# Scheduling of the hi/lo split of the merged output y on the Scalar and GpSimd engines, in the hybrid block kernel

A Trainium2 kernel in raw Bass, reviewed for correctness before it was run.

## The reference

~~~python
import jax, jax.numpy as jnp
from jax import lax
import numpy as np
D_MODEL = 1024
BATCH = 1
SEQ = 512
DEPTH = 2
CHUNK = 64
EPS = 1e-6
ROPE_THETA = 10000.0
MASK_VALUE = -1e30
A_HEADS = 8
A_KV_HEADS = 2
A_HEAD_DIM = 64
A_WIDTH = A_HEADS * A_HEAD_DIM
A_KV_WIDTH = A_KV_HEADS * A_HEAD_DIM
WINDOW = 128
WINDOW_CHUNKS = WINDOW // CHUNK
B_GROUPS = 8
B_GROUP_DIM = 64
B_WIDTH = B_GROUPS * B_GROUP_DIM
B_BLOCK = 128
C_HEADS = 4
C_KEY_DIM = 128
C_VAL_DIM = 128
C_WIDTH = C_HEADS * C_KEY_DIM
N_BRANCH = 3
BRANCH_WIDTH = 512
IN_SIZES = (A_WIDTH, A_KV_WIDTH, A_KV_WIDTH, A_WIDTH,
            B_WIDTH, B_WIDTH, B_WIDTH,
            C_WIDTH, C_WIDTH, C_WIDTH, C_WIDTH,
            N_BRANCH * D_MODEL)
IN_WIDTH = sum(IN_SIZES)
SPLIT_IDX = tuple(int(i) for i in np.cumsum(IN_SIZES)[:-1])
kernel_name = "hybrid_swa_gmlp_hgrn2_block"
def rmsnorm(x, g):
    x32 = x.astype(jnp.float32)
    y = x32 * lax.rsqrt(jnp.mean(x32 * x32, axis=-1, keepdims=True) + EPS)
    return y.astype(x.dtype) * g
def layernorm(x, g, b):
    x32 = x.astype(jnp.float32)
    mu = jnp.mean(x32, axis=-1, keepdims=True)
    var = jnp.mean(jnp.square(x32 - mu), axis=-1, keepdims=True)
    return ((x32 - mu) * lax.rsqrt(var + EPS)).astype(x.dtype) * g + b
def rope(x, positions):
    hd = x.shape[-1]
    inv_freq = ROPE_THETA ** (-jnp.arange(0, hd, 2, dtype=jnp.float32) / hd)
    ang = positions.astype(jnp.float32)[..., None] * inv_freq
    cos = jnp.cos(ang)[:, :, None, :]
    sin = jnp.sin(ang)[:, :, None, :]
    x32 = x.astype(jnp.float32)
    x1, x2 = x32[..., : hd // 2], x32[..., hd // 2:]
    out = jnp.concatenate([x1 * cos - x2 * sin, x2 * cos + x1 * sin], axis=-1)
    return out.astype(x.dtype)
def sliding_window_attention(q, k, v, sinks):
    b_, s_ = q.shape[0], q.shape[1]
    nc = s_ // CHUNK
    rep = A_HEADS // A_KV_HEADS
    qc = q.reshape(b_, nc, CHUNK, A_KV_HEADS, rep, A_HEAD_DIM)
    pad = ((0, 0), ((WINDOW_CHUNKS - 1) * CHUNK, 0), (0, 0), (0, 0))
    kc = jnp.pad(k, pad).reshape(b_, nc + WINDOW_CHUNKS - 1, CHUNK, A_KV_HEADS, A_HEAD_DIM)
    vc = jnp.pad(v, pad).reshape(b_, nc + WINDOW_CHUNKS - 1, CHUNK, A_KV_HEADS, A_HEAD_DIM)
    kb = jnp.concatenate([kc[:, j:j + nc] for j in range(WINDOW_CHUNKS)], axis=2)
    vb = jnp.concatenate([vc[:, j:j + nc] for j in range(WINDOW_CHUNKS)], axis=2)
    key_chunk = (jnp.arange(nc)[:, None] - (WINDOW_CHUNKS - 1)
                 + jnp.arange(WINDOW)[None, :] // CHUNK)
    valid = key_chunk >= 0
    s = jnp.einsum('bnqgrd,bnkgd->bngrqk', qc, kb).astype(jnp.float32) * (A_HEAD_DIM ** -0.5)
    s = jnp.where(valid[None, :, None, None, None, :], s, MASK_VALUE)
    sink = jnp.broadcast_to(sinks.astype(jnp.float32).reshape(1, 1, A_KV_HEADS, rep, 1, 1),
                            s.shape[:-1] + (1,))
    p = jax.nn.softmax(jnp.concatenate([s, sink], axis=-1), axis=-1)[..., :-1]
    o = jnp.einsum('bngrqk,bnkgd->bnqgrd', p.astype(v.dtype), vb)
    return o.reshape(b_, s_, A_WIDTH)
def spatial_gating(u, v, w_s, b_s, ln_g, ln_b):
    b_, s_ = u.shape[0], u.shape[1]
    nb = s_ // B_BLOCK
    v = layernorm(v, ln_g, ln_b)
    vb = v.reshape(b_, nb, B_BLOCK, B_GROUPS, B_GROUP_DIM)
    pos_chunk = jnp.arange(B_BLOCK) // CHUNK
    mask = pos_chunk[None, :] <= pos_chunk[:, None]
    w = jnp.where(mask[None], w_s, jnp.zeros_like(w_s))
    sv = jnp.einsum('gts,bnsgc->bntgc', w, vb) + b_s.T[None, None, :, :, None]
    return u * sv.reshape(b_, s_, B_WIDTH)
def hgrn2_chunkwise(q, k, v, logf):
    b_, s_, h, dk = q.shape
    dv = v.shape[-1]
    nc = s_ // CHUNK
    def to_chunks(t):
        return t.astype(jnp.float32).reshape(b_, nc, CHUNK, h, t.shape[-1]).transpose(1, 0, 3, 2, 4)
    qs, ks, vs, gs = to_chunks(q), to_chunks(k), to_chunks(v), to_chunks(logf)
    causal = jnp.tril(jnp.ones((CHUNK, CHUNK), dtype=bool))[:, :, None]
    def step(state, inp):
        qc, kc, vc, gc = inp
        bcum = jnp.cumsum(gc, axis=2)
        diff = bcum[:, :, :, None, :] - bcum[:, :, None, :, :]
        decay = jnp.where(causal, jnp.exp(jnp.where(causal, diff, 0.0)), 0.0)
        attn = jnp.sum(qc[:, :, :, None, :] * kc[:, :, None, :, :] * decay, axis=-1)
        o = (jnp.einsum('bhts,bhse->bhte', attn, vc)
             + jnp.einsum('bhtd,bhde->bhte', qc * jnp.exp(bcum), state))
        blast = bcum[:, :, -1:, :]
        new_state = (jnp.exp(blast)[:, :, 0, :, None] * state
                     + jnp.einsum('bhsd,bhse->bhde', kc * jnp.exp(blast - bcum), vc))
        return new_state, o
    s0 = jnp.zeros((b_, h, dk, dv), jnp.float32)
    _, o = lax.scan(step, s0, (qs, ks, vs, gs))
    return o.transpose(1, 0, 3, 2, 4).reshape(b_, s_, h, dv)
def setup_inputs(seed: int = 0) -> dict:
    key = jax.random.key(seed)
    ks = jax.random.split(key, 16)
    f32 = jnp.float32
    x = jax.random.normal(ks[0], (BATCH, SEQ, D_MODEL), f32)
    offsets = jax.random.randint(ks[1], (BATCH, 1), 0, 1024, dtype=jnp.int32)
    positions = (offsets + jnp.arange(SEQ, dtype=jnp.int32)[None, :]).astype(jnp.int32)
    w_in = jax.random.normal(ks[2], (DEPTH, D_MODEL, IN_WIDTH), f32) * D_MODEL ** -0.5
    b_merge = jax.random.normal(ks[3], (DEPTH, N_BRANCH, D_MODEL), f32) * 0.1
    w_branch = jax.random.normal(ks[4], (DEPTH, N_BRANCH, BRANCH_WIDTH, D_MODEL), f32) * BRANCH_WIDTH ** -0.5
    w_out = jax.random.normal(ks[5], (DEPTH, D_MODEL, D_MODEL), f32) * (0.5 * D_MODEL ** -0.5)
    norm_g = 1.0 + 0.05 * jax.random.normal(ks[6], (DEPTH, D_MODEL), f32)
    final_g = 1.0 + 0.05 * jax.random.normal(ks[7], (D_MODEL,), f32)
    attn_sinks = 0.5 * jax.random.normal(ks[8], (DEPTH, A_HEADS), f32)
    sp_w = jax.random.normal(ks[9], (DEPTH, B_GROUPS, B_BLOCK, B_BLOCK), f32) * (0.5 * B_BLOCK ** -0.5)
    sp_b = 1.0 + 0.1 * jax.random.normal(ks[10], (DEPTH, B_GROUPS, B_BLOCK), f32)
    sp_ln_g = 1.0 + 0.05 * jax.random.normal(ks[11], (DEPTH, B_WIDTH), f32)
    sp_ln_b = 0.05 * jax.random.normal(ks[12], (DEPTH, B_WIDTH), f32)
    hgrn_lb = jax.random.normal(ks[13], (DEPTH, C_WIDTH), f32)
    hgrn_norm_g = 1.0 + 0.05 * jax.random.normal(ks[14], (DEPTH, C_WIDTH), f32)
    return {"x": x, "positions": positions, "w_in": w_in, "b_merge": b_merge,
            "w_branch": w_branch, "w_out": w_out, "norm_g": norm_g, "final_g": final_g,
            "attn_sinks": attn_sinks, "sp_w": sp_w, "sp_b": sp_b, "sp_ln_g": sp_ln_g,
            "sp_ln_b": sp_ln_b, "hgrn_lb": hgrn_lb, "hgrn_norm_g": hgrn_norm_g}
def reference(x, positions, w_in, b_merge, w_branch, w_out, norm_g, final_g,
              attn_sinks, sp_w, sp_b, sp_ln_g, sp_ln_b, hgrn_lb, hgrn_norm_g):
    b_, s_ = x.shape[0], x.shape[1]
    lb_soft = jax.nn.softmax(hgrn_lb.astype(jnp.float32), axis=0)
    lower_bounds = jnp.cumsum(lb_soft, axis=0) - lb_soft[0]
    for l in range(DEPTH):
        h = rmsnorm(x, norm_g[l])
        proj = h @ w_in[l]
        (a_q, a_k, a_v, a_gate, b_u, b_v, b_gate,
         c_q, c_f, c_i, c_gate, merge) = jnp.split(proj, SPLIT_IDX, axis=-1)
        qa = rope(a_q.reshape(b_, s_, A_HEADS, A_HEAD_DIM), positions)
        ka = rope(a_k.reshape(b_, s_, A_KV_HEADS, A_HEAD_DIM), positions)
        va = a_v.reshape(b_, s_, A_KV_HEADS, A_HEAD_DIM)
        out_a = sliding_window_attention(qa, ka, va, attn_sinks[l]) * jax.nn.silu(a_gate)
        out_b = spatial_gating(jax.nn.gelu(b_u), jax.nn.gelu(b_v), sp_w[l], sp_b[l],
                               sp_ln_g[l], sp_ln_b[l]) * jax.nn.silu(b_gate)
        lb = jnp.clip(lower_bounds[l], 0.0, 1.0).reshape(C_HEADS, C_KEY_DIM)
        fr = c_f.reshape(b_, s_, C_HEADS, C_KEY_DIM).astype(jnp.float32)
        f = lb + (1.0 - lb) * jax.nn.sigmoid(fr)
        logf = jnp.log(f)
        kk = 1.0 - f
        oc = hgrn2_chunkwise(c_q.reshape(b_, s_, C_HEADS, C_KEY_DIM), kk,
                             c_i.reshape(b_, s_, C_HEADS, C_VAL_DIM), logf)
        oc = rmsnorm(oc, hgrn_norm_g[l].reshape(C_HEADS, C_VAL_DIM)).astype(x.dtype)
        out_c = oc.reshape(b_, s_, C_WIDTH) * jax.nn.silu(c_gate)
        branches = jnp.stack([out_a, out_b, out_c], axis=2)
        gates = jax.nn.sigmoid(merge.reshape(b_, s_, N_BRANCH, D_MODEL) + b_merge[l])
        mixed = jnp.einsum('bsnc,ncd->bsnd', branches, w_branch[l])
        y = jnp.sum(gates * mixed, axis=2) @ w_out[l]
        x = x + y
    return rmsnorm(x, final_g)
_drawn_inputs = setup_inputs
def setup_inputs(seed=0):
    import zlib
    import numpy as np
    out = dict(_drawn_inputs(seed))
    spreads = {}
    factors = {'b_merge': 5.188,
     'attn_sinks': 62.35,
     'sp_b': 3.819,
     'sp_ln_g': 21.896,
     'sp_ln_b': 22.33,
     'hgrn_norm_g': 5.009}
    for name, (base, spread) in spreads.items():
        noise = np.random.default_rng([zlib.crc32(name.encode()), seed]).standard_normal(out[name].shape)
        drawn = base * np.exp(spread * noise) if base else spread * noise
        out[name] = __import__('jax').numpy.asarray(drawn.astype(out[name].dtype))
    for name, factor in factors.items():
        out[name] = (out[name] * factor).astype(out[name].dtype)
    return out
~~~

## The kernel before

This version deadlocked:

~~~text
DeadlockException: Deadlock detected!
simulate(): machine quiescent with 45 timeline(s) still parked — deadlock:
  core 0 I-3314: parked on DeviceAcquire { device: Engine { engine: PE, component: WAIT_STAGE }, role: OTHER, parts: DeviceParts { mask: 65535, mode: 0 } }
  core 0 I-3314: parked on SemWait { wait: SyncWait { sync_type: semaphore, id: 161, ant_name: Some("y_lo"), wait_mode: sem_ge_imm, wait_value: Some(8), wait_reg: None }, receive_overhead_ns: 29 }
  core 0 I-3315: parked on DeviceAcquire { device: Engine { engine: PE, component: WAIT_STAGE }, role: OTHER, parts: DeviceParts { mask: 65535, mode: 0 } }
  core 0 I-3316: parked on DeviceAcquire { device: Engine { engine: PE, component: WAIT_STAGE }, role: OTHER, parts: DeviceParts { mask: 65535, mode: 0 } }
  core 0 I-3318: parked on DeviceAcquire { device: Engine { engine: PE, component: WAIT_STAGE }, role: OTHER, parts: DeviceParts { mask: 65535, mode: 0 } }
  core 0 I-3319: parked on DeviceAcquire { device: Engine { engine: PE, component: WAIT_STAGE }, role: OTHER, parts: DeviceParts { mask: 65535, mode: 0 } }
  core 0 I-3320: parked on DeviceAcquire { device: Engine { engine: PE, component: WAIT_STAGE }, role: OTHER, parts: DeviceParts { mask: 65535, mode: 0 } }
  core 0 I-3321: parked on DeviceAcquire { device: Engine { engine: PE, component: WAIT_STAGE }, role: OTHER, parts: DeviceParts { mask: 65535, mode: 0 } }
[cut]
~~~

Parts that the change does not touch are left out, as marked.

~~~python
from contextlib import ExitStack
import numpy as np
import concourse.bass as bass
from concourse import mybir
DEPTH, T, D = 2, 512, 1024
P = 128
KT = D // P
TB = T // P
A_HEADS, HD = 8, 64
EPS = 1e-6
ROPE_THETA = 10000.0
MASK_VALUE = -1e30
AQ, AK, AV, AG, BU, BV, BG, CQ, CF, CI, CG, MG = (
    int(v) for v in np.cumsum([0, 512, 128, 128, 512, 512, 512, 512, 512, 512, 512, 512]))
UC = 256
KB = 1024
UNITS = ([("q", 0), ("q", 1), ("kv", 0)]
         + [(k, p) for p in range(2) for k in ("cf", "cq", "ci")]
         + [("bv", 0), ("bv", 1), ("ag", 0), ("ag", 1), ("bu", 0), ("bu", 1)]
         + [("bg", 0), ("bg", 1), ("cg", 0), ("cg", 1)]
         + [(k, p * 3 + n) for p in range(4) for n in range(3) for k in ("merge", "mix")]
         + [("out", o) for o in range(4)])
NU = len(UNITS)
NJ = 2 * NU
FIRST = {}
for _u, (_k, _i) in enumerate(UNITS):
    FIRST[(_k, _i)] = 2 * _u
BY_VECTOR = ("cf", "mix", "out")
EVAC_NO, _c = [], {"a": 0, "v": 0}
# ... lines 30 to 33 left out
SG_JOBS = [n for n in range(NJ) if UNITS[n // 2][0] in ("ag", "bu", "bg", "cg")]
GATE_JOBS = [n for n in SG_JOBS if UNITS[n // 2][0] != "bu"]
BRANCH = {"ag": 0, "bg": 1, "cg": 2}
LEVELS = 7
DIAG = (12, 24)
NJP = 3
WB, RB = 2, 3
def constants():
# ... lines 42 to 58 left out
    c[:, o + P] = np.tile(freq, P // (HD // 2))
    return c
def build(nc, x, positions, w_in, b_merge, w_branch, w_out, norm_g, final_g, attn_sinks, sp_w, sp_b,
          sp_ln_g, sp_ln_b, hgrn_lb, hgrn_norm_g, consts, out):
    f32, f32r, i32 = mybir.dt.float32, mybir.dt.float32r, mybir.dt.int32
    ALU = mybir.AluOpType
    ACT = mybir.ActivationFunctionType
    AX = mybir.AxisListType.X
    SCALE = HD ** -0.5
    NC_ = consts.shape[1]
    ctx = ExitStack()
    with ctx:
# ... lines 71 to 77 left out
        XT = at("xT", [P, KT, T], region(16))
        HH = at("h_hi", [P, KT, T], r_hh := region(16), f32r)
        HL = at("h_lo", [P, KT, T], region(16), f32r)
        r_raw = region(8 * RB)
        RAW = at("w_raw", [P, RB, KT * UC], r_raw)
        WLO = at("w_lo", [P, RB, KT * UC], r_raw, f32r)
        WHI = at("w_hi", [P, WB, KT * UC], region(8 * WB), f32r)
        r_brh, r_brl = region(24), region(24)
        BRH = at("branch_hi", [P, 3, 4, T], r_brh, f32r)
        BRL = at("branch_lo", [P, 3, 4, T], r_brl, f32r)
        OX = at("branch_out", [P, 3, 4, T], r_brh)
        r_ob, r_oc3 = r_brh + 8 * KB, r_brh + 22 * KB
        SPW = at("sp_w_rows", [P, 8, P], r_ob)
        LNG = at("ln_g", [P, T], r_ob + 4 * KB)
        LNB = at("ln_b", [P, T], r_ob + 6 * KB)
        SPB = at("sp_b_rows", [2, 4, P], r_oc3)
        PR = at("probs", [P, 2, TB, P], r_brl)
        VA = at("v_a", [P, TB, P], r_brl + 4 * KB)
        KP = at("k_rot", [P, T], r_brl + 6 * KB)
        BC = [at(f"decay_cum{p}", [P, 2, T], r_brl + (8 + 8 * p) * KB) for p in range(2)]
        KK = [at(f"key_c{p}", [P, 2, T], r_brl + (12 + 8 * p) * KB) for p in range(2)]
        r_scr = region(40)
        YH = at("y_hi", [P, KT, T], r_scr, f32r)
        YL = at("y_lo", [P, KT, T], r_scr + 16 * KB, f32r)
        GM = at("merge_gate", [P, 2, 2, T], r_scr + 32 * KB)
        XTOK = at("x_tokens", [P, TB, D], r_scr)
        QP = at("q_rot", [P, 4, T], r_scr)
        GV = at("gelu_v", [P, TB, T], r_scr)
        PT = at("probsT", [P, 2, T], r_scr + 8 * KB)
        WT = at("sp_wT", [P, 8, P], r_scr + 8 * KB)
        QC = [at(f"query_c{p}", [P, 2, T], r_scr + (12 + 4 * p) * KB) for p in range(2)]
        VC = at("v_c", [P, TB, T], r_scr + 20 * KB)
        XL = [at(f"level_ops{b}", [P, 2 * T], r_scr + (28 + 4 * b) * KB) for b in range(2)]
        KHT = at("k_hatT", [P, 2, 3, P], r_scr + 36 * KB)
        VB = at("v_a_even", [P, TB, P], r_scr + 36 * KB)
        E = [at(f"decay{b}", [P, 2 * T], region(4)) for b in range(2)]
        SS = at("sum_sq", [P, T], r_e := base[0] - 8 * KB)
        RS = at("rstd", [P, T], r_e + 4 * KB)
        r_at = region(4)
        AT = at("attnT", [P, 2, T], r_at)
        R1 = at("rope_cos", [P, T], r_at)
        R2 = at("rope_sin", [P, T], r_at + 2 * KB)
        TP = at("product", [P, 2, T], r_at)
        ST = at("state", [P, 2, 3, P], region(3))
        r_sg = region(4)
        SG = at("gate", [P, 2, T], r_sg)
        QR = at("q_raw", [P, 2, T], r_sg)
        TT = at("full", [P, 2, T], region(4))
        CST = at("consts", [P, NC_], region(NC_ * 4 / KB))
        ONE = at("ones", [P, P], region(0.5))
        COS = at("cos", [P, T], region(2))
        SIN = at("sin", [P, T], region(2))
# ... lines 130 to 132 left out
        VL = small[:, 0:96].rearrange("p (l c) -> p l c", l=2)
        VC48 = small[:, 96:144]
        FG = small[:, 144:152]
        SK, NSK = small[:, 152:160], small[:, 160:168]
        MX = small[:, 168:172]
        NM = small[:, 172:180].rearrange("p (b t) -> p b t", b=2)
        SM = small[:, 180:188].rearrange("p (b t) -> p b t", b=2)
        ES = small[:, 188:196].rearrange("p (b t) -> p b t", b=2)
        DN = small[:, 196:200]
        RD = small[:, 200:204]
        BS = small[:, 204:228].rearrange("p (b s) -> p b s", b=4)
        MV = small[:, 228:236].rearrange("p (b s) -> p b s", b=4)
        RL = small[:, 236:240]
        EP = small[:, 240:241]
        PIH = small[:, 241:242]
        VR = at("vec_rows", [96, P], r_brl)
        LBT = at("lb_work", [P, 64], r_brl + 1 * KB)
        POSI = at("pos_int", [P, T], r_brh, i32)
        ANG = at("angle", [P, T], r_brh + 2 * KB)
        TRN = at("turns", [P, T], r_brh + 4 * KB)
        SH = at("sin_half", [P, T], r_brh + 6 * KB)
        CH = at("cos_half", [P, T], r_brh + 8 * KB)
        OUT = at("out_tokens", [P, TB, D], r_hh)
        ID = CST[:, 0:P]
        ROT = CST[:, P:2 * P]
        o_sel = 2 * P + 64 * LEVELS
        SEL = CST[0:2, o_sel:o_sel + P]
        FREQ = CST[:, o_sel + P:o_sel + P + 1]
# ... lines 161 to 165 left out
        PJ = [ctx.enter_context(nc.psum_tensor(f"pj{b}", [P, T], f32)) for b in range(NJP)]
        M = [ctx.enter_context(nc.psum_tensor(f"mx{b}", [P, T], f32)) for b in range(5)]
        def sem(name):
            return ctx.enter_context(nc.semaphore(name))
# ... lines 170 to 214 left out
        def unit_loads(layer, u):
# ... lines 216 to 219 left out
            if kind in ("q", "ag"):
                c0 = (AQ if kind == "q" else AG) + 2 * HD * i
                tiles = buf.rearrange("p k (j g d) -> p k g j d", j=2, g=2)
                return [(tiles[:, :, g, j, :], w(c0 + 4 * HD * g + HD * j, HD)) for g in range(2) for j in range(2)]
            if kind == "mix":
                p, n = divmod(i, 3)
                rows = w_branch[layer, n, :, p * UC:(p + 1) * UC]
# ... lines 227 to 237 left out
        def unit_size(u):
            return 4 * UC if UNITS[u][0] == "mix" else KT * UC
        RAW_IN, _n = [], [0] * RB
        for u in range(NU):
            kind, i = UNITS[u]
            _n[u % RB] += 16 * (4 if kind in ("q", "ag") else 2 if kind == "mix" and i % 3 == 0 else 1)
            RAW_IN.append(_n[u % RB])
        block = ctx.enter_context(nc.Block())
# ... lines 246 to 284 left out
        def _(pe):
# ... lines 286 to 298 left out
            def project(n):
# ... lines 300 to 320 left out
                ah, al, kn = HH, HL, KT
                if kind == "mix":
                    ah, al, kn = BRH[:, i % 3], BRL[:, i % 3], 4
                elif kind == "out":
                    ah, al = YH, YL
                for k in range(kn):
                    if n == 0:
                        pe.wait_ge(h_lo_pool, k + 1)
                    if kind == "mix" and k == 0 and i < 3 and t == 0:
                        pe.wait_ge(br_lo, 4 * (i + 1))
                    if n == FIRST[("out", 0)]:
                        pe.wait_ge(y_lo, k + 1)
                    wh, wl = (w[:, k, t * P:(t + 1) * P] for w in (hi, lo))
# ... lines 334 to 366 left out
            def attend(i):
                j, g = divmod(i, 2)
                pe.wait_ge(pT_evac, i + 1)
                pe.wait_ge(first_zero, 1)
                evacuated(pe, FIRST[("kv", 0)] + 1)
                if g == 0 and j >= 1:
                    pe.wait_ge(oa_evac, j)
# ... lines 374 to 381 left out
            def diagonal(p):
                evacuated(pe, FIRST[("cq", p)] + 1)
                pe.wait_ge(c_keys, p + 1)
                if p == 1:
# ... lines 386 to 408 left out
            def state_updates(p):
                pe.wait_ge(khT_evac, p + 1)
                evacuated(pe, FIRST[("ci", p)] + 1)
                for hh in range(2):
                    h = 2 * p + hh
# ... lines 414 to 440 left out
            def spatial(ct):
# ... lines 442 to 445 left out
                if ct == 3:
                    pe.wait_ge(gated, SG_JOBS.index(FIRST[("bu", 0)]) + 1)
                bank = M[ct % 3]
                pe.matmul(bank[:, :].rearrange("p (n t) -> p n t", t=P), SEL,
# ... lines 450 to 496 left out
        def _(act):
# ... lines 498 to 508 left out
            act.wait_ge(p_vec, 2)
            act.activation(SH[:, :], ANG[:, :], ACT.Sin)
            act.activation(CH[:, :], TRN[:, :], ACT.Sin, bias=PIH, scale=-1.0).then_inc(p_sin, 1)
            for k in range(KT):
                act.wait_ge(xT_evac, k + 1)
                if k >= 2:
                    act.wait_ge(p_ss, k - 1)
                act.activation(TP[:, k % 2, :], XT[:, k, :], ACT.Square).then_inc(p_sq, 1)
            def rsqrt(dst, src, scale):
                chained(act.activation(dst, src, ACT.Ln, bias=EP, scale=scale))
                return act.activation(dst, dst, ACT.Exp, scale=-0.5)
            def split_hi(u):
                n = unit_size(u)
                act.wait_ge(raw_in[u % RB], RAW_IN[u])
                if u >= WB:
                    act.wait_ge(pj_done, 2 * (u - WB) + 2)
                act.activation(WHI[:, u % WB, 0:n], RAW[:, u % RB, 0:n], ACT.Copy).then_inc(w_hi, 1)
            def evac(n):
                u, t = n // 2, n % 2
                kind, i = UNITS[u]
                src = PJ[n % NJP][:, :]
                done = act_evac
                if kind in BY_VECTOR:
                    return
                act.wait_ge(pj_done, n + 1)
                if kind == "q" or (kind == "kv" and t == 0):
                    if n >= 2:
                        act.wait_ge(rope_done, n - 1)
                    act.activation(QR[:, n % 2, :], src, ACT.Copy).then_inc(done, 1)
                elif kind == "kv":
                    v = src.rearrange("p (b c) -> p b c", b=TB)
                    act.activation(VB[0:64, :, :], v[0:64], ACT.Copy)
                    act.activation(VB[64:128, 1:TB, :], v[64:128, 0:TB - 1], ACT.Copy)
                    act.activation(VA[:, :, :], v, ACT.Copy).then_inc(done, 1)
                elif kind == "cq":
                    act.activation(QC[i][:, t, :], src, ACT.Copy).then_inc(done, 1)
                elif kind == "ci":
                    act.activation(VC[:, 2 * t:2 * t + 2, i * UC:(i + 1) * UC],
                                   src.rearrange("p (b c) -> p b c", b=2), ACT.Copy).then_inc(done, 1)
                elif kind == "bv":
                    if i == 0 and t == 0:
                        act.wait_ge(scores_done, A_HEADS)
                    act.activation(GV[:, 2 * t:2 * t + 2, i * UC:(i + 1) * UC],
                                   src.rearrange("p (b c) -> p b c", b=2), ACT.Gelu_apprx_tanh).then_inc(done, 1)
                elif kind in ("ag", "bg", "cg", "bu"):
                    s = SG_JOBS.index(n)
                    if s >= 2:
                        act.wait_ge(gated, s - 1)
                    fn = ACT.Gelu_apprx_tanh if kind == "bu" else ACT.Silu
                    act.activation(SG[:, s % 2, :], src, fn).then_inc(done, 1)
                else:
                    p, b = divmod(i, 3)
                    if i >= 2:
                        evacuated(act, FIRST[("mix", i - 2)] + 1)
                    c = 8 * b + 2 * p + t
                    act.activation(GM[:, i % 2, t, :], src, ACT.Sigmoid, bias=bm[:, c:c + 1]).then_inc(done, 1)
            def softmax_exp(i):
                head = i // 2 + 4 * (i % 2)
                act.wait_ge(negmax_ready, i + 1)
                if i >= 2:
                    act.wait_ge(pT_done, i - 1)
                for tb in range(TB):
                    act.activation(PR[:, i % 2, tb, :], M[0][:, tb * P:(tb + 1) * P], ACT.Exp,
                                   bias=NM[:, i % 2, tb:tb + 1], scale=SCALE, accum_out=SM[:, i % 2, tb:tb + 1])
                act.activation(ES[:, i % 2, :], NM[:, i % 2, :], ACT.Exp, bias=SK[:, head:head + 1])\
                   .then_inc(exp_done, 1)
            def probsT_out(i):
                act.wait_ge(pT_done, i + 1)
                if i >= 2:
                    act.wait_ge(pv_done, i - 1)
                act.activation(PT[:, i % 2, :], M[1][:, :], ACT.Copy).then_inc(pT_evac, 1)
            def forget(p):
                evacuated(act, FIRST[("cf", p)] + 1)
                act.activation(KK[p][:, :, :], BC[p][:, :, :], ACT.Sigmoid).then_inc(sig_ready, 1)
                act.wait_ge(sig_ready, p + 1)
                for hh in range(2):
                    h = 2 * p + hh
                    last = act.activation(BC[p][:, hh, :], KK[p][:, hh, :], ACT.Ln,
                                          bias=lb[:, h:h + 1], scale=oml[:, h:h + 1])
                last.then_inc(logf_ready, 1)
            def decay_exp(p, lev):
                act.wait_ge(diff_done, (LEVELS + 1) * p + lev + 1)
                act.activation(E[lev % 2][:, :], E[lev % 2][:, :], ACT.Exp).then_inc(decay_ready, 1)
            def block_exp(p):
                act.wait_ge(diff_done, (LEVELS + 1) * (p + 1))
                act.wait_ge(ops_ready, LEVELS * (p + 1))
                act.activation(E[1][:, 0:6 * P], E[1][:, 0:6 * P], ACT.Exp)
                act.activation(E[0][:, :], BC[p][:, :, :].rearrange("p h t -> p (h t)"), ACT.Exp)\
                   .then_inc(decay_ready, 1)
            def khatT_out(p):
                act.wait_ge(khT_done, p + 1)
                if p == 1:
                    act.wait_ge(upd_done, 1)
                for hh in range(2):
                    last = act.activation(KHT[:, hh, :, :], M[3 + hh][:, 0:3 * P].rearrange("p (c d) -> p c d", c=3),
                                          ACT.Copy)
                last.then_inc(khT_evac, 1)
            def recurrent_evac(p):
                act.wait_ge(oc_done, p + 1)
                for hh in range(2):
                    act.activation(OX[:, 2, 2 * p + hh, :], M[3 + hh][:, :], ACT.Copy)
                    last = act.activation(AT[:, hh, :], M[3 + hh][:, :], ACT.Square)
                last.then_inc(oc_evac, 1)
            def head_rstd(p):
                act.wait_ge(ocn_done, p + 1)
                for hh in range(2):
                    last = act.activation(AT[:, hh, :], M[3 + hh][:, :], ACT.Ln, bias=EP, scale=1.0 / P)
                chained(last)
                act.activation(AT[:, :, :], AT[:, :, :], ACT.Exp, scale=-0.5).then_inc(oc_rstd, 1)
            def spatialT_out():
                act.wait_ge(wT_done, 1)
                act.wait_ge(pv_done, A_HEADS)
                for b in range(2):
                    last = act.activation(WT[:, 4 * b:4 * b + 4, :],
                                          M[b][:, :].rearrange("p (g t) -> p g t", g=4), ACT.Copy)
                last.then_inc(wT_evac, 1)
            def ln_rsqrt():
                act.wait_ge(ln_stats, 1)
                rsqrt(RL, MV[:, :, 1], 1.0).then_inc(ln_rstd, 1)
            def branch_hi(n):
                gi = GATE_JOBS.index(n)
                act.wait_ge(gated, SG_JOBS.index(n) + 1)
                kind = UNITS[n // 2][0]
                ct = n - FIRST[(kind, 0)]
                act.activation(BRH[:, BRANCH[kind], ct, :], TT[:, gi % 2, :], ACT.Copy).then_inc(br_hi, 1)
            def y_high(m):
                act.wait_ge(y_full, m + 1)
                act.activation(YH[:, m, :], TT[:, m % 2, :], ACT.Copy).then_inc(y_hi, 1)
            def square_x(m):
                evacuated(act, FIRST[("out", 0)] + m)
                if m >= 2:
                    act.wait_ge(ss_added, m - 1)
                act.activation(TP[:, m % 2, :], XT[:, m, :], ACT.Square).then_inc(sq_ready, 1)
            phase = {n: [] for n in range(NJ + 4)}
            for i in range(A_HEADS):
                phase[10 + i].append((probsT_out, i))
                phase[8 + i].append((softmax_exp, i))
            for p, d in enumerate(DIAG):
                phase[FIRST[("cf", p)] + 2].append((forget, p))
                for lev in range(LEVELS):
                    phase[d - 1 + lev].append((decay_exp, p, lev))
                phase[d + LEVELS].append((block_exp, p))
                phase[d + LEVELS + 2].append((khatT_out, p))
                phase[d + LEVELS + 4].append((recurrent_evac, p))
                phase[d + LEVELS + 5].append((head_rstd, p))
            phase[19].append((spatialT_out,))
            phase[22].append((ln_rsqrt,))
            for n in GATE_JOBS:
                phase[n + 1].append((branch_hi, n))
            for m in range(KT):
                phase[FIRST[("mix", 3 * (m // 2) + 2)] + 2 + m % 2].append((y_high, m))
                phase[FIRST[("out", 0)] + m + 1].append((square_x, m))
            with act.Fori(0, DEPTH) as layer:
                steps[0] = 0
                act.wait_ge(norm_sum, 1)
                rsqrt(RS[:, :], M[4][:, :], 1.0 / D).then_inc(rstd_ready, 1)
                split_hi(0)
                for k in range(KT):
                    act.wait_ge(full_ready, k + 1)
                    act.activation(HH[:, k, :], TT[:, k % 2, :], ACT.Copy).then_inc(h_hi, 1)
                    if k == 3:
                        split_hi(1)
                act.wait_ge(side_in, 16 * 5)
                for n in range(NJ + 4):
                    if n > 0 and n % 2 == 0 and n // 2 + 1 < NU:
                        split_hi(n // 2 + 1)
                    for f, *a in phase[n]:
                        f(*a)
                    if n < NJ:
                        evac(n)
                act.drain().then_inc(layer_done, 1)
                act.wait_ge(layer_go, layer + 1)
            act.wait_ge(e_sum, 1)
            act.activation(RS[:, :], M[4][:, :], ACT.Ln, bias=EP, scale=1.0 / D).then_inc(p_act, 1)
            act.wait_ge(p_act, 1)
            act.activation(RS[:, :], RS[:, :], ACT.Exp, scale=-0.5).then_inc(e_rstd, 1)
            for n in range(2 * TB):
                tb, half = divmod(n, 2)
                act.wait_ge(e_tr, n + 1)
                act.activation(OUT[:, tb, half * T:(half + 1) * T], M[n % 4][:, :], ACT.Copy).then_inc(e_evac, 1)
        @block.gpsimd
        def _(pool):
            pool.memset(ONE[:, :], 1.0)
            pool.memset(EP, EPS)
            pool.memset(PIH, float(np.pi / 2)).then_inc(fill_done, 1)
            def sub(dst, full, hi):
                return pool.tensor_tensor(out=dst, in0=full, in1=hi.bitcast(f32), op=ALU.subtract)
            def split_lo(u):
                n = unit_size(u)
                pool.wait_ge(w_hi, u + 1)
                sub(WLO[:, u % RB, 0:n], RAW[:, u % RB, 0:n], WHI[:, u % WB, 0:n]).then_inc(w_lo, 1)
            def ln_affine():
                pool.wait_ge(side_in, 16 * 5)
                pool.wait_ge(ln_scaled, 1)
                pool.tensor_tensor(out=GV[:, :, :], in0=GV[:, :, :], op=ALU.mult,
                                   in1=LNG[:, :].unsqueeze(1).to_broadcast([P, TB, T])).then_inc(pool_step, 1)
                pool.wait_ge(pool_step, 1)
                pool.tensor_tensor(out=GV[:, :, :], in0=GV[:, :, :], op=ALU.add,
                                   in1=LNB[:, :].unsqueeze(1).to_broadcast([P, TB, T])).then_inc(gv_ready, 1)
            def branch_lo(n):
                gi = GATE_JOBS.index(n)
                pool.wait_ge(br_hi, gi + 1)
                kind = UNITS[n // 2][0]
                ct = n - FIRST[(kind, 0)]
                if kind == "bg" and ct == 0:
                    pool.wait_ge(oc_done, 1)
                if kind == "cg" and ct == 0:
                    pool.wait_ge(oc_done, 2)
                sub(BRL[:, BRANCH[kind], ct, :], TT[:, gi % 2, :], BRH[:, BRANCH[kind], ct, :]).then_inc(br_lo, 1)
            def y_low(m):
                pool.wait_ge(y_hi, m + 1)
                sub(YL[:, m, :], TT[:, m % 2, :], YH[:, m, :]).then_inc(y_lo, 1)
            phase = {n: [] for n in range(NJ + 4)}
            phase[23].append((ln_affine,))
            for n in GATE_JOBS:
                phase[n + 1].append((branch_lo, n))
            for m in range(KT):
                phase[FIRST[("mix", 3 * (m // 2) + 2)] + 2 + m % 2].append((y_low, m))
            with pool.Fori(0, DEPTH) as layer:
                split_lo(0)
                for k in range(KT):
                    pool.wait_ge(h_hi, k + 1)
                    sub(HL[:, k, :], TT[:, k % 2, :], HH[:, k, :]).then_inc(h_lo_pool, 1)
                    if k == 3:
                        split_lo(1)
                for n in range(NJ + 4):
                    if n > 0 and n % 2 == 0 and n // 2 + 1 < NU:
                        split_lo(n // 2 + 1)
                    for f, *a in phase[n]:
                        f(*a)
                pool.drain()
                pool.wait_ge(layer_done, 4)
                pool.sem_clear(range(first_num, last_num + 1))
                pool.sem_inc(layer_go, 1)
        @block.vector
        def _(dve):
            steps = [0]
            def chained(ins):
                steps[0] += 1
                ins.then_inc(vec_step, 1)
                dve.wait_ge(vec_step, steps[0])
            psteps = [0]
            dve.wait_ge(vecT_done, 1)
            dve.tensor_copy(LBT[:, 24:32], M[4][:, 72:80])
            dve.tensor_copy(FG, M[4][:, 80:88])
            dve.tensor_copy(VL[:, :, 0:36], M[4][:, 0:72].rearrange("p (l c) -> p l c", l=2)).then_inc(p_vec, 1)
            L0, L1, mx = LBT[:, 24:28], LBT[:, 28:32], LBT[:, 0:4]
            def pchain(ins):
                psteps[0] += 1
                ins.then_inc(pro_step, 1)
                dve.wait_ge(pro_step, psteps[0])
            dve.wait_ge(p_vec, 1)
            pchain(dve.tensor_tensor(out=mx, in0=L0, in1=L1, op=ALU.max))
            dve.tensor_tensor(out=LBT[:, 4:8], in0=L0, in1=mx, op=ALU.subtract)
            dve.tensor_tensor(out=LBT[:, 8:12], in0=L1, in1=mx, op=ALU.subtract).then_inc(p_diff, 1)
            dve.wait_ge(pos_in, 16)
            dve.wait_ge(cst_in, 16)
            pchain(dve.tensor_copy(ANG[:, :], POSI[:, :]))
            pchain(dve.tensor_scalar(ANG[:, :], ANG[:, :], FREQ, None, ALU.mult))
            magic = 1.5 * 2.0 ** 23
            two_pi = 2.0 * np.pi
            c1 = 6.28125
            c2 = float(np.float32(np.round((two_pi - c1) * 2.0 ** 21) / 2.0 ** 21))
            c3 = float(np.float32(two_pi - c1 - c2))
            pchain(dve.tensor_scalar(TRN[:, :], ANG[:, :], float(1.0 / two_pi), magic, ALU.mult, ALU.add))
            pchain(dve.tensor_scalar(TRN[:, :], TRN[:, :], -magic, None, ALU.add))
            for c in (c1, c2, c3):
                pchain(dve.scalar_tensor_tensor(out=ANG[:, :], in0=TRN[:, :], scalar=-c, in1=ANG[:, :],
                                                op0=ALU.mult, op1=ALU.add))
            pchain(dve.tensor_scalar(ANG[:, :], ANG[:, :], 0.5, None, ALU.mult))
            dve.scalar_tensor_tensor(out=TRN[:, :], in0=ANG[:, :], scalar=-1.0, in1=ANG[:, :],
                                     op0=ALU.mult, op1=ALU.max).then_inc(p_vec, 1)
            dve.wait_ge(p_exp, 1)
            e0, e1, sm, p0, p1 = (LBT[:, c:c + 4] for c in (12, 16, 32, 36, 40))
            pchain(dve.tensor_tensor(out=sm, in0=e0, in1=e1, op=ALU.add))
            pchain(dve.reciprocal(sm, sm))
            pchain(dve.tensor_tensor(out=p0, in0=e0, in1=sm, op=ALU.mult))
            pchain(dve.tensor_tensor(out=p1, in0=e1, in1=sm, op=ALU.mult))
            pchain(dve.tensor_tensor(out=p1, in0=p0, in1=p1, op=ALU.add))
            pchain(dve.tensor_tensor(out=VL[:, 0, 36:40], in0=p0, in1=p0, op=ALU.subtract))
            pchain(dve.tensor_tensor(out=VL[:, 1, 36:40], in0=p1, in1=p0, op=ALU.subtract))
            pchain(dve.tensor_scalar(VL[:, :, 36:40], VL[:, :, 36:40], 0.0, 1.0, ALU.max, ALU.min))
            pchain(dve.tensor_scalar(VL[:, :, 40:44], VL[:, :, 36:40], -1.0, 1.0, ALU.mult, ALU.add))
            pchain(dve.tensor_scalar(VL[:, :, 44:48], VL[:, :, 40:44], -1.0, None, ALU.mult))
            dve.wait_ge(p_sin, 1)
            pchain(dve.tensor_tensor(out=SIN[:, :], in0=SH[:, :], in1=CH[:, :], op=ALU.mult))
            pchain(dve.tensor_scalar(SIN[:, :], SIN[:, :], 2.0, None, ALU.mult))
            pchain(dve.tensor_tensor(out=COS[:, :], in0=SH[:, :], in1=SH[:, :], op=ALU.mult))
            dve.tensor_scalar(COS[:, :], COS[:, :], -2.0, 1.0, ALU.mult, ALU.add).then_inc(p_trig, 1)
            for k in range(KT):
                dve.wait_ge(p_sq, k + 1)
                if k == 0:
                    dve.tensor_copy(SS[:, :], TP[:, 0, :]).then_inc(p_ss, 1)
                else:
                    dve.wait_ge(p_ss, k)
                    dve.tensor_tensor(out=SS[:, :], in0=SS[:, :], in1=TP[:, k % 2, :], op=ALU.add).then_inc(p_ss, 1)
            dve.wait_ge(p_trig, 1)
            def evac(n):
                u, t = n // 2, n % 2
                kind, i = UNITS[u]
                if kind not in BY_VECTOR:
                    return
                src = PJ[n % NJP][:, :]
                dve.wait_ge(pj_done, n + 1)
                if kind == "cf":
                    dve.tensor_scalar(BC[i][:, t, :], src, -44.0, None, ALU.max).then_inc(vec_evac, 1)
                elif kind == "mix":
                    p, b = divmod(i, 3)
                    evacuated(dve, FIRST[("merge", i)] + t)
                    if b == 0:
                        if p == 0:
                            dve.wait_ge(br_lo, 12)
                            dve.wait_ge(oc_ready, 2)
                        else:
                            dve.wait_ge(y_lo, 2 * p)
                        dve.tensor_tensor(out=TT[:, t, :], in0=src, in1=GM[:, i % 2, t, :], op=ALU.mult)\
                           .then_inc(vec_evac, 1)
                        return
                    dve.tensor_tensor(out=TP[:, t, :], in0=src, in1=GM[:, i % 2, t, :], op=ALU.mult)\
                       .then_inc(vec_evac, 1)
                    evacuated(dve, n)
                    add = dve.tensor_tensor(out=TT[:, t, :], in0=TT[:, t, :], in1=TP[:, t, :], op=ALU.add)
                    if b == 2:
                        add.then_inc(y_full, 1)
                    else:
                        chained(add)
                else:
                    m = 2 * i + t
                    if m == 0:
                        dve.wait_ge(full_ready, KT)
                    dve.tensor_tensor(out=XT[:, m, :], in0=src, in1=XT[:, m, :], op=ALU.add).then_inc(vec_evac, 1)
            def rope(r):
                evacuated(dve, r)
                if r >= 1:
                    dve.wait_ge(rope_done, r)
                dst = QP[:, r, :] if r < 4 else KP[:, :]
                dve.tensor_tensor(out=R1[:, :], in0=QR[:, r % 2, :], in1=COS[:, :], op=ALU.mult)
                dve.wait_ge(rot_done, r + 1)
                chained(dve.tensor_tensor(out=R2[:, :], in0=M[r % 2][:, :], in1=SIN[:, :], op=ALU.mult))
                dve.tensor_tensor(out=dst, in0=R1[:, :], in1=R2[:, :], op=ALU.add).then_inc(rope_done, 1)
            def neg_max(i):
                head = i // 2 + 4 * (i % 2)
                dve.wait_ge(scores_done, i + 1)
                chained(dve.memset(M[0][0:64, 64:128], MASK_VALUE))
                if i >= 1:
                    dve.wait_ge(negmax_ready, i)
                chained(dve.reduce_max(MX, M[0][:, :].rearrange("p (b k) -> p b k", b=TB), AX))
                if i >= 2:
                    dve.wait_ge(exp_done, i - 1)
                dve.tensor_scalar(NM[:, i % 2, :], MX, -SCALE, NSK[:, head:head + 1], ALU.mult, ALU.min)\
                   .then_inc(negmax_ready, 1)
            def normalise(i):
                dve.wait_ge(exp_done, i + 1)
                if i >= 1:
                    dve.wait_ge(probs_ready, i)
                chained(dve.tensor_tensor(out=DN, in0=SM[:, i % 2, :], in1=ES[:, i % 2, :], op=ALU.add))
                chained(dve.reciprocal(RD, DN))
                dve.tensor_tensor(out=PR[:, i % 2, :, :], in0=PR[:, i % 2, :, :],
                                  in1=RD.unsqueeze(2).to_broadcast([P, TB, P]), op=ALU.mult).then_inc(probs_ready, 1)
            def attn_out(j):
                dve.wait_ge(pv_done, 2 * j + 2)
                dve.tensor_copy(OX[:, 0, j, :], M[2][:, :]).then_inc(oa_evac, 1)
            def keys_and_sums(p):
                dve.wait_ge(logf_ready, p + 1)
                for hh in range(2):
                    h = 2 * p + hh
                    dve.tensor_scalar(KK[p][:, hh, :], KK[p][:, hh, :], noml[:, h:h + 1], oml[:, h:h + 1],
                                      ALU.mult, ALU.add)
# ... lines 877 to 897 left out
            def operands(p, lev):
# ... lines 899 to 907 left out
                if lev == 0:
                    evacuated(dve, FIRST[("cq", p)] + 1)
                dve.tensor_tensor(out=o[:, :, 1, :], in0=q[:, :, 1, :], in1=e[:, :, 1, :], op=ALU.mult)\
                   .then_inc(ops_ready, 1)
# ... lines 912 to 975 left out
            def layer_norm_stats():
                evacuated(dve, FIRST[("bv", 1)] + 1)
                for tb in range(TB):
                    last = dve.bn_stats(BS[:, tb, :], GV[:, tb, :])
# ... lines 980 to 989 left out
            def gate_product(n):
                s = SG_JOBS.index(n)
                kind = UNITS[n // 2][0]
                ct = n - FIRST[(kind, 0)]
                evacuated(dve, n)
                if kind == "bu":
# ... lines 996 to 1005 left out
                if kind == "bg":
                    dve.wait_ge(gated, SG_JOBS.index(FIRST[("bu", 0)] + ct) + 1)
                if kind == "cg":
                    dve.wait_ge(oc_ready, ct // 2 + 1)
# ... lines 1010 to 1024 left out
            for p, d in enumerate(DIAG):
                phase[FIRST[("cf", p)] + 3].append((keys_and_sums, p))
                phase[d - 1].append((diffs, p, 0))
                phase[d + 1].append((take_diagonal, p))
# ... lines 1029 to 1046 left out
            for m in range(KT):
                phase[FIRST[("out", 0)] + m + 2].append((sum_squares, m))
            with dve.Fori(0, DEPTH) as layer:
                steps[0] = 0
# ... lines 1051 to 1072 left out
_INS = ["x", "positions", "w_in", "b_merge", "w_branch", "w_out", "norm_g", "final_g", "attn_sinks", "sp_w",
        "sp_b", "sp_ln_g", "sp_ln_b", "hgrn_lb", "hgrn_norm_g"]
def kernel(**inputs):
# ... lines 1076 to 1082 left out
    args = {n[3:]: nc.dram_tensor(n, a.shape, _mybir.dt.from_np(a.dtype), kind="ExternalInput").ap()
            for n, a in arrays.items()}
    o = nc.dram_tensor("out_0", (1, T, D), _mybir.dt.float32, kind="ExternalOutput").ap()
# ... lines 1086 to 1088 left out
~~~

## The change

The merged output y is built on VectorE in `TT`, then split into a rounded high part `YH` on ScalarE and a remainder `YL` on GpSimd, which the `out` projection reads. The change moves both halves of the split one job slot earlier in the static schedules of the two engines. Each slice is then split in the slot right after the `mix` job that completes it, and the last slice is ready before ScalarE starts the sum of squares for the next norm.

~~~diff
--- before.py
+++ after.py
@@ -655,9 +655,9 @@
             phase[22].append((ln_rsqrt,))
             for n in GATE_JOBS:
                 phase[n + 1].append((branch_hi, n))
             for m in range(KT):
-                phase[FIRST[("mix", 3 * (m // 2) + 2)] + 2 + m % 2].append((y_high, m))
+                phase[FIRST[("mix", 3 * (m // 2) + 2)] + 1 + m % 2].append((y_high, m))
                 phase[FIRST[("out", 0)] + m + 1].append((square_x, m))
             with act.Fori(0, DEPTH) as layer:
                 steps[0] = 0
                 act.wait_ge(norm_sum, 1)
@@ -722,9 +722,9 @@
             phase[23].append((ln_affine,))
             for n in GATE_JOBS:
                 phase[n + 1].append((branch_lo, n))
             for m in range(KT):
-                phase[FIRST[("mix", 3 * (m // 2) + 2)] + 2 + m % 2].append((y_low, m))
+                phase[FIRST[("mix", 3 * (m // 2) + 2)] + 1 + m % 2].append((y_low, m))
             with pool.Fori(0, DEPTH) as layer:
                 split_lo(0)
                 for k in range(KT):
                     pool.wait_ge(h_hi, k + 1)
~~~

## The check

The check is the build for the chip, then a run in the instruction-level simulator with its race detector on. The run must end, and the outputs must be finite and agree with the reference within bounds. The ways it can end:

A. it passes
B. a data race: two accesses to the same memory (SBUF, PSUM or DRAM) that nothing orders, a PSUM bank conflict among them
C. a semaphore race: a wait that different increments can meet, or an increment or clear that is not ordered with a wait and can change what the wait sees
D. deadlock or hang: instructions wait on each other for ever, whether the build finds the cycle, the simulator stops, or the run times out
E. NaN or inf turns up in an output or on the way
F. wrong values: finite, but they differ from the reference by more than the check allows
G. a read of memory that was never written or still holds another tile's data, or an access out of bounds
H. the build refuses the kernel: no space, an operand or instruction that the hardware rules do not allow, or a check of the builder such as low-precision accumulation
I. the chip stops the program with an error

## The review, before the run

**Job numbers.** `FIRST[("mix", i)]` is 40 + 4i and `FIRST[("merge", i)]` is 38 + 4i. The last mix unit, i = 11, holds jobs 84 and 85. `out` starts at job 86, and NJ = 94.

**The reported deadlock.** PE is parked on `y_lo` >= 8, which is the k = 7 wait of job 86.
- In the old schedule `y_high(7)` sat in phase 87, where m = 0 had already appended `square_x(0)`.
- `square_x(0)` waits `evacuated(act, FIRST[("out", 0)] + m)`, so it needs job 86 evacuated. Job 86 needs `y_lo` = 8, which needs `y_high(7)`, which stands behind `square_x(0)` on the same engine.
- That cycle explains the report exactly.

**New slots.** `y_high`/`y_low` for m = 0..7 sit in phases 49, 50, 61, 62, 73, 74, 85 and 86. `square_x(0)` stays at 87, so every split precedes it in ScalarE order.

**Is any split now too early?** Each new wait traces back to earlier work.
- `y_high(6)` at 85 waits `y_full` >= 7, from VectorE `evac(84)`. That needs PE job 84 and merge job 82, which ScalarE evacuated at n = 82.
- `y_high(7)` at 86 waits `y_full` >= 8, from `evac(85)`. That needs PE job 85 and merge job 83.
- Unit 42's weights were split at n = 82. Banks `PJ[84 % 3]` and `PJ[85 % 3]` held jobs 81 and 82, both evacuated without later ScalarE work.
- At n = 86 `split_hi(44)` runs first and waits `pj_done` >= 86, which is job 85. It needs nothing from `out`.
- The odd slices now run before ScalarE evacuates the next merge job. For m = 1, `y_high(1)` precedes `evac(50)`, but `evac(49)` needs only merge job 47 and PE job 49, whose bank held job 46. Units 31 and 37 repeat the pattern.

**GpSimd order.** At n = 86 `split_lo(44)` waits `w_hi` >= 45, raised by ScalarE before its `y_high(7)`. `y_low(7)` then waits `y_hi` >= 8. Eight increments of each of `y_full`, `y_hi` and `y_lo` meet waits up to 8 per layer.

**The rest of `out`.**
- `split_hi(45)` at n = 88 needs job 87, and `split_hi(46)` at n = 90 needs job 89. Their weights were split at n = 84 and n = 86.
- `square_x(m)` at 87 + m needs job 86 + m and, from m = 2, `ss_added` >= m - 1. The sum for m - 2 is in VectorE phase 86 + m. No cycle appears.
- The last phase used is 95, below NJ + 4 = 98.

**Buffers.**
- Within a layer, the next group rewrites `TT[:, m % 2, :]` only after `dve.wait_ge(y_lo, 2 * p)`, so both split readers are finished.
- `square_x(0)` and `square_x(1)` overwrite `TP`, which VectorE last read in the adds that raise `y_full` to 7 and 8. ScalarE has now waited on both values before phase 87.
- `YH` and `YL` overlay `XTOK`, `QP`, `GV`, `PT`, `WT`, `QC`, `VC` and part of `XL`. `y_full` follows PE job 48 or later, after those readers. The order comes from semaphores, so the slot move does not weaken it.
- `GM` starts at `r_scr + 32 * KB`, past the end of `YL`.

**Semaphores across layers.** Pool clears the range after `layer_done` reaches 4, and the others wait on `layer_go`. The move leaves this untouched.

**Numerics and shapes.** The instructions and operands are identical; only their place in the streams changes.

**Least trusted place.** If the parked PE instruction belongs to the first layer, as the cycle implies, jobs 86 to 93, the semaphore clear, the second layer and the epilogue have not yet run in this form. Parts of those are left out of the listing. The visible waits in them are consistent.

Chances: A 0.79, B 0.05, C 0.02, D 0.06, E 0.01, F 0.04, G 0.01, H 0.01, I 0.01.

Forecast: A

## The result

The version passed the check.

## Why

**The earlier run and its cycle.** Both `FIRST[("mix", i)]` = 40 + 4i and `FIRST[("out", 0)]` = 86 follow from `UNITS`. Under the old offset `+ 2 + m % 2`, the splits for m = 6 and 7 fell in phases 86 and 87. The loop over m appends `square_x(0)` to phase 87 at m = 0 and `y_high(7)` to it at m = 7.

So the old ScalarE stream ran `y_high(6)` in phase 86, then in phase 87 first `square_x(0)` and only after it `y_high(7)`. The waiter `square_x(0)` stands ahead of the holder `y_high(7)`. It waits in `evacuated(act, FIRST[("out", 0)] + m)` for job 86. Job 86 on PE waits in `pe.wait_ge(y_lo, k + 1)` for 8. That value needs `y_low(7)`, which waits for `y_hi` = 8 from `y_high(7)`. The report shows PE parked on `y_lo` with `wait_value: Some(8)`, which matches. It is cut, and no ScalarE line is visible in it.

**Why the new order ends.** The splits now sit in phases 49, 50, 61, 62, 73, 74, 85 and 86. In phase 86 ScalarE runs `split_hi(44)`, which needs `pj_done` >= 86, that is job 85, and then `y_high(7)`. Neither needs an `out` job. `square_x(0)` follows in phase 87. The completed check confirms that no cycle is left on any engine, in both layers.

**How much room the slot has.** The loop runs `phase[n]` before `evac(n)`. `y_high(7)` needs VectorE `evac(85)`, which waits for merge job 83 in `evacuated(dve, FIRST[("merge", i)] + t)`. In phase 83, `y_high(7)` would stand ahead of the ScalarE `evac(83)` it depends on, and that would be a new cycle. By the printed lines, and with `y_high(6)` kept ahead of it, it fits phases 84 to 86, or phase 87 if appended before `square_x(0)`. None of these other placements was run.

**The GpSimd line.** GpSimd has no `square_x`. With only the ScalarE line changed, `y_low(7)` in phase 87 would stand behind `split_lo(44)`, whose `w_hi` >= 45 ScalarE supplies at n = 86. By that reading the ScalarE line alone removes this cycle, and the GpSimd line keeps the pair in step. Not run.

**Memory order.**
- `TT`: VectorE starts the next group only after `dve.wait_ge(y_lo, 2 * p)`. `y_low(m)` itself follows `y_high(m)` through `y_hi`, so both readers are done.
- `TP`: `square_x(0)` and `square_x(1)` overwrite halves last read by the adds that raise `y_full` to 7 and 8. ScalarE waits for both values in phases 85 and 86.
- `YH` and `YL` overlay branch scratch. The first `y_full` follows VectorE's `dve.wait_ge(br_lo, 12)` and `dve.wait_ge(oc_ready, 2)` in program order, so the branches are finished before the first write.

**Counts.** Per layer, eight increments each of `y_full`, `y_hi` and `y_lo` meet waits up to 8. Operands and arithmetic did not change.

**Not settled.** The runs do not separate the effects of the two changed lines. They do not show whether the earlier split saves time. That the old run stopped in the first layer follows from the cycle and is not printed in the report.

## On a chip

The simulator pass leaves open whether the hi/lo split (ScalarE `ACT.Copy` into `f32r`, then GpSimd `ALU.subtract`) and the activation functions keep the same accuracy on silicon. On the functions, the Trainium skill page "ScalarE: Activation LUTs" says results are not fp32-exact and gives `exp` a budget of 400 ULP; on the `f32r` rounding, nothing shown decides. The new order rests on semaphores and on each engine's program order, and no chip run is shown.

## The review in hindsight

The forecast was right. The deciding step was reading phase 87 in append order: `y_high(7)` "stands behind `square_x(0)` on the same engine". That reproduced the reported wait for `y_lo` >= 8. The review then showed that `y_high(7)` in phase 86 needs only jobs up to 85. It also checked the opposite risk, a split placed too early, through the merge evacuations, the banks and the weight splits.

Two places were thinner. For the overlay of `YH` and `YL` it said that "The order comes from semaphores" and named only `y_full`. The printed waits `dve.wait_ge(br_lo, 12)` and `dve.wait_ge(oc_ready, 2)` supply the link, though the increments of `oc_ready` are in lines left out. It also did not separate the two changed lines: only the ScalarE list holds both `square_x` and the split, so only that line bears on the reported cycle.

Its caution about the `out` jobs, the semaphore clear and the second layer was fair, since the deadlocked run could not have finished any of them and parts of that code are left out.

## What to carry to other kernels

When per-engine streams are built from slot lists, write out the real order inside each shared slot, append order included. Then check that no entry waits for work that depends on a later entry of the same engine.
When a step is moved earlier to break such a cycle, check the other end as well: everything it waits for must come from instructions ahead of it on its own engine, or from work on other engines that does not depend on this step or on a later instruction of its engine.
After a deadlock is fixed, treat the code behind the stall as never run, and check its buffer reuse and semaphore counts afresh.
